# A change to a kernel

A Trainium2 kernel in raw Bass. Each change is traced through the code before it is run; then its result is given, and at the end why.

## The inputs

From the reference program:

~~~python
D_MODEL = 1024
BATCH = 1
SEQ = 256
DEPTH = 2
GRID_W = 64
CTX_LEN = 256
N_MIXERS = 2
POOL_WINDOWS = (2, 4, 8, 16)
POOL_GROUP = D_MODEL // len(POOL_WINDOWS)
DN_HEADS = 8
DN_DK = D_MODEL // DN_HEADS
DN_DV = D_MODEL // DN_HEADS
DN_CONV = 5
DN_CHUNK = 64
DN_HK = DN_HEADS * DN_DK
DN_HV = DN_HEADS * DN_DV
DN_PROJ = 2 * DN_HK + 2 * DN_HV + 4 * DN_HEADS
N_GROUPS = 4
EXPERTS_PER_GROUP = 4
N_EXPERTS = N_GROUPS * EXPERTS_PER_GROUP
TOP_K = 2
D_EXPERT = D_MODEL // 4
DEEPNORM_ALPHA = (2.0 * DEPTH) ** 0.25
DEEPNORM_BETA = (8.0 * DEPTH) ** -0.25
LN_EPS = 1e-5
N_POOL_LAYERS = (DEPTH + 1) // 2
N_DN_LAYERS = DEPTH // 2
kernel_name = "hybrid_pool_deltanet_moe_prefix_dit"
~~~

The reference program's inputs, by name, type and shape:

~~~text
x: float32 [1, 256, 1024]
c: float32 [1, 1024]
ctx: float32 [1, 256, 1024]
c_ctx: float32 [1024]
w_mod: float32 [2, 1024, 6144]
b_mod: float32 [2, 6144]
ln_g: float32 [2, 2, 1024]
ln_b: float32 [2, 2, 1024]
pool_w: float32 [1, 4, 256, 256]
pool_scale: float32 [1, 1024]
dn_w_in: float32 [1, 1024, 4128]
dn_conv: float32 [1, 5, 3072]
dn_a_log: float32 [1, 2, 8]
dn_dt_bias: float32 [1, 2, 8]
dn_norm: float32 [1, 128]
dn_w_out: float32 [1, 1024, 1024]
w_router: float32 [1024, 16]
b_router: float32 [16]
w_gate: float32 [2, 16, 1024, 256]
w_up: float32 [2, 16, 1024, 256]
w_down: float32 [2, 16, 256, 1024]
~~~

## The kernel

This version passes the check below. Parts that the changes do not touch are left out, as marked.

~~~python
import math
from contextlib import ExitStack
import concourse.bass as bass
from concourse import mybir
F32 = mybir.dt.float32
I32 = mybir.dt.int32
U32 = mybir.dt.uint32
ALU = mybir.AluOpType
ACT = mybir.ActivationFunctionType
AXX = mybir.AxisListType.X
P = 128
D = 1024
KD = D // P
SEQ = 256
CTX = 256
GRID_W = 64
DEPTH = 2
HALF = P // 2
MT = SEQ // HALF
XT = SEQ // P
N_GROUPS = 4
PER_GROUP = 4
N_EXPERTS = N_GROUPS * PER_GROUP
FE = D // 4
FC = FE // P
TILE = 64
TILES = 36
PAD = 8 * MT * P
EXPERT_SLOTS = 4
MAX_TILES = MT * P // TILE
WINDOWS = (2, 4, 8, 16)
NW = len(WINDOWS)
PG = D // NW
HEADS = 8
TAPS = 5
ALPHA = (2.0 * DEPTH) ** 0.25
LN_EPS = 1e-5
L2_EPS = 1e-6
BANK = 512
NCH = 6 * D // BANK
QUAD = 4
NQ = NCH // QUAD
SLOTS = 6
COL = P // QUAD
SHIFT1, SCALE1, GATE1, SHIFT2, SCALE2, GATE2 = range(6)
CONV_ROWS = TAPS * 3 * D // P
C_IDENT, C_ONES, C_UPPER, C_UPPER_IN, C_LOWER_IN, C_IOTA = 0, 3, 4, 5, 6, 7
C_NEG_F, C_NEG_B = 11, 12
C_LEVEL_F, C_LEVEL_B = 13, 20
C_SEL_MIX, C_SEL_LAT = 1, 2
C_SLOT = 27
N_CONST = 28
EARLY = 3 * P
LEVELS = 7
def declare(nc, ctx):
    class Names:
        pass
    m = Names()
    def sb(name, shape, dt=F32):
        return ctx.enter_context(nc.sbuf_tensor(name, shape, dt))
    m.const = sb("const", [P, N_CONST * P])
    m.x = sb("x_rows", [P, MT, D])
    m.h = sb("h_rows", [P, MT, D])
    m.hT = sb("h_cols", [P, KD, MT * P])
    m.mod = sb("modulation", [P, 6 * D])
    m.sums = sb("mod_sums", [P, 2, BANK])
    m.c_cols = sb("c_cols", [P, KD, COL])
    m.ln = sb("ln_vectors", [P, 2, D])
    m.ring = sb("weight_ring", [P, 6, 2048])
    m.arena = sb("arena", [P, 14336])
    m.c_rows = sb("c_rows", [2 * KD, P])
    m.c_silu = sb("c_silu", [2 * KD, P])
    m.small = sb("small", [P, 768])
    m.meta = sb("tile_counts", [P, 2 * N_EXPERTS + 1], I32)
    m.token_of = sb("token_of_slot", [TILE, TILES], U32)
    m.place_of = sb("place_of_slot", [P, TILES], U32)
    m.row_now = sb("row_now", [TILE, 2], U32)
    m.place_now = sb("place_now", [P, 2], U32)
    m.ps = ctx.enter_context(nc.psum_tensor("banks", [P, 8, BANK], F32))
    return m
def columns(m):
    class Names:
        pass
    v = Names()
    c = m.const
    v.ident = c[:, C_IDENT * P:(C_IDENT + 1) * P]
    v.spread = [c[:, i * P:(i + 1) * P] for i in (C_SEL_MIX, C_SEL_LAT)]
    v.ones = c[:, C_ONES * P:(C_ONES + 1) * P]
    v.upper = c[:, C_UPPER * P:(C_UPPER + 1) * P]
    v.upper_in = c[:, C_UPPER_IN * P:(C_UPPER_IN + 1) * P]
    v.lower_in = c[:, C_LOWER_IN * P:(C_LOWER_IN + 1) * P]
    a = m.arena
    v.pool_m = a[:, 0:8192].rearrange("p (w t n) -> p w t n", w=NW, t=MT)
    v.pool_w = a[:, 8192:10240].rearrange("p (w c n) -> p w c n", w=NW, c=PG // P)
    v.tmp = a[:, 10240:12288].rearrange("p (b n) -> p b n", b=2)
    v.pool_scale = a[:, 12288:13312]
    w = 3 * 2048
    v.rows_in = [a[0:TILE, w + u * D:w + (u + 1) * D] for u in range(2)]
    v.rows_flat = a[0:TILE, w + 2048:w + 3072]
    v.rows = v.rows_flat.rearrange("p (n k) -> p k n", k=KD)
    v.slots_T = a[:, w + 3072:w + 3584].rearrange("p (k n) -> p k n", k=KD)
    w += 3584 + 928
    v.silu = a[:, w:w + P]
    v.hid_rows = a[:, w + P:w + 2 * P]
    v.hidden = a[:, w + 2 * P:w + 3 * P].rearrange("p (f n) -> p f n", f=FC)
    v.y_tile = [a[:, w + 384 + u * BANK:w + 384 + (u + 1) * BANK] for u in range(2)]
    v.back = a[:, 0:8192].rearrange("p (t c n) -> p t c n", t=MT, c=2)
    r = 12288
    v.logits_T = a[0:N_EXPERTS, r:r + 512]
    v.lo_hot = a[:, r + 512:r + 1024].rearrange("p (j n) -> p j n", n=TILE)
    v.hi_hot = a[:, 10240:10240 + 288].rearrange("p (j n) -> p j n", n=TILES)
    v.dest = a[:, 10240 + 288:10240 + 352]
    v.masked = a[:, 10240 + 352:10240 + 416]
    r += 128
    v.over = a[0:N_EXPERTS, r + 1408:r + 1416]
    v.expert_tiles = a[0:N_EXPERTS, r + 1416:r + 1417]
    v.tiles_wide = a[0:N_EXPERTS, r + 1424:r + 1552]
    v.place = a[:, r + 1552:r + 1560]
    v.place_bits = a[:, r + 1664:r + 1664 + 24 + TILES + 4].bitcast(U32)
    v.place_parts = a[:, r + 1584:r + 1600]
    v.beaten = a[:, r + 1608:r + 1800]
    v.row_id = c[:, C_SLOT * P + TILE:C_SLOT * P + TILE + 2 * MT].rearrange("p (c t) -> p c t", c=2)
    v.half_id = c[:, C_SLOT * P + TILE + 2 * MT:C_SLOT * P + TILE + 2 * MT + 1]
    s = m.small
    v.w_router = s[:, 0:128].rearrange("p (k e) -> p k e", k=KD)
    v.b_router = s[:, 128:144]
    v.scores = s[:, 144:208]
    v.sel = s[:, 208:272]
    v.pairs = s[:, 272:368]
    v.combine = s[:, 368:432]
    v.hot = s[:, 432:496]
# ... lines 132 to 143 left out
class Layer:
    def __init__(self, n, tiles, x_tiles):
        self.n, self.tiles, self.x_tiles = n, tiles, x_tiles
        self.tag = f"moe{n}_"
        self.h_base = n * MT
        self.turn_base = 2 * n * MT
def build(nc, in_x, in_c, in_ctx, in_c_ctx, in_w_mod, in_b_mod,
# ... lines 151 to 154 left out
    with ExitStack() as ctx:
# ... lines 156 to 158 left out
        def s(name):
            if name not in sems:
                sems[name] = ctx.enter_context(nc.semaphore(name))
            return sems[name]
        L0 = Layer(0, MT, tuple(range(MT)))
        L1 = Layer(1, XT, (0, 2))
        LN_BASE = {"ln0a_": 0, "ln0b_": MT, "ln1a_": 2 * MT, "ln1b_": 2 * MT + XT}
        H_BASE = {"ln0a_": 0, "ln1a_": MT}
        block = ctx.enter_context(nc.Block())
        def mod_vec(which):
            return m.mod[:, which * D:(which + 1) * D]
        def mod_slot(n):
            return n % SLOTS if n < 5 * KD else 4 + n % 2
        def mod_loaded(n):
            slot = mod_slot(n)
            return f"mod_w{slot}", 16 * sum(1 for i in range(n + 1) if mod_slot(i) == slot)
        def mod_before(n):
            return max((i for i in range(n) if mod_slot(i) == mod_slot(n)), default=None)
        def sp_mod_bias(sp, q):
            layer, part = divmod(q, NQ)
            if q < 2:
                sp.wait_ge(s("sums_clear"), 1)
            else:
                sp.wait_ge(s("mod_spread"), QUAD * (q - 1))
            row = in_b_mod[layer].rearrange("(q j n) -> q j n", q=NQ, j=QUAD)
            for j in range(QUAD):
                sp.dma_start(m.sums[j * COL:j * COL + 2, q % 2, :], row[part, j].partition_broadcast(2)
                             ).then_inc(s(f"mod_b{q % 2}"), 16)
        def sp_mod(sp, q, k0=0, k1=KD):
            layer, part = divmod(q, NQ)
            src = in_w_mod[layer].rearrange("(k p) n -> k p n", p=P)
            for k in range(k0, k1):
                n = KD * q + k
                if mod_before(n) is not None:
                    sp.wait_ge(s("mod_mm"), mod_before(n) + 1)
                sp.dma_start(m.ring[:, mod_slot(n), :], src[k][:, part * QUAD * BANK:(part + 1) * QUAD * BANK]
                             ).then_inc(s(mod_loaded(n)[0]), 16)
                if k == 0:
                    sp_mod_bias(sp, q)
        def pe_mod(pe, q, k):
            n = KD * q + k
            if k == 0 and q > 0:
                pe.wait_ge(s("mod_summed"), q)
            pe.wait_ge(s(mod_loaded(n)[0]), mod_loaded(n)[1])
            w = m.ring[:, mod_slot(n), :].rearrange("p (j n) -> p j n", j=QUAD)
            for j in range(QUAD):
                mm = pe.matmul(m.ps[j * COL:(j + 1) * COL, 0, :], m.c_cols[:, k, :], w[:, j, :],
                               start=(k == 0), stop=(k == KD - 1))
            mm.then_inc(s("mod_mm"), 1)
        def pe_mod_spread(pe, q, which):
            pe.wait_ge(s("mod_summed"), q + 1)
            for j in range(QUAD):
                n = QUAD * q + j
                if n >= 2:
                    pe.wait_ge(s("mod_ready"), n - 1)
                rows = slice(j * COL, j * COL + 2)
                pe.matmul(m.ps[:, 1 + j % 2, :], v.spread[which][rows, :], m.sums[rows, q % 2, :], start=True, stop=True
                          ).then_inc(s("mod_spread"), 1)
        def dve_mod(dve, q):
            dve.wait_ge(s("mod_mm"), KD * (q + 1))
            dve.wait_ge(s(f"mod_b{q % 2}"), 16 * QUAD * (q // 2 + 1))
            dve.tensor_tensor(m.sums[:, q % 2, :], m.ps[:, 0, :], m.sums[:, q % 2, :], ALU.add).then_inc(s("mod_summed"), 1)
        def act_mod(act, q):
            for j in range(QUAD):
                n = QUAD * (q % NQ) + j
                act.wait_ge(s("mod_spread"), QUAD * q + j + 1)
                act.copy(m.mod[:, n * BANK:(n + 1) * BANK], m.ps[:, 1 + j % 2, :]).then_inc(s("mod_ready"), 1)
# ... lines 226 to 255 left out
        def dve_modulate(dve, tag, n, xt, ht, which):
            c = LN_BASE[tag] + n
            dve.wait_ge(s("ln_x"), c + 1)
            h = m.h[:, ht, :]
            hc = H_BASE[tag] + n
            dve.scalar_tensor_tensor(out=h, in0=mod_vec(which[1]), scalar=1.0, in1=m.x[:, xt, :],
                                     op0=ALU.add, op1=ALU.mult).then_inc(s("ln_h_scaled"), 1)
            dve.wait_ge(s("ln_h_scaled"), hc + 1)
            dve.tensor_tensor(h, h, mod_vec(which[0]), ALU.add).then_inc(s("ln_h"), 1)
        def act_norm(act, tag, n, xt):
            b = n % 2
            c = LN_BASE[tag] + n
            act.wait_ge(s("ln_var"), c + 1)
            act.activation(v.std[:, b:b + 1], v.mean_var[:, b, 1:2], ACT.Sqrt, bias=v.eps).then_inc(s("ln_std"), 1)
            act.wait_ge(s("ln_centre"), c + 1)
            act.activation(v.tmp[:, b, :], m.x[:, xt, :], ACT.Identity, bias=v.shift_ln[:, b:b + 1],
                           scale=v.rstd[:, b:b + 1]).then_inc(s("ln_normed"), 1)
# ... lines 273 to 285 left out
        def sp_expert(sp, L, e, slot):
            n = L.n * N_EXPERTS + e
            for a, w in ((0, w_gate_flat), (1, w_up_flat)):
                sp.dma_start(gate_up_flat[slot][:, a, :], w[bass.ds(n * D, D), :].rearrange("(p k) f -> p (k f)", p=P)
                             ).then_inc(s(f"expert_w{slot}"), 16)
            sp.dma_start(expert_down[slot], w_down_flat[bass.ds(n * FE, FE), :].rearrange("(c p) n -> p c n", p=P)
                         ).then_inc(s(f"expert_w{slot}"), 16)
        def expert_count(eng, e):
            nt = eng.value_load(m.meta[0:1, bass.ds(e, 1)], min_val=1, max_val=MAX_TILES)
            tb = eng.value_load(m.meta[0:1, bass.ds(e + N_EXPERTS, 1)], min_val=0, max_val=32)
            return nt, tb
        def tile_total(eng):
            return eng.value_load(m.meta[0:1, 2 * N_EXPERTS:2 * N_EXPERTS + 1], min_val=N_EXPERTS, max_val=32)
        def sp_moe_first(sp, L):
            for slot in range(2):
                sp_expert(sp, L, slot, slot)
        def sp_moe(sp, L):
            sp.wait_ge(s("h_stored"), 16 * (L.h_base + L.tiles))
            sp.wait_ge(s("router_mm"), 5 * L.n + 1)
            sp_expert(sp, L, 3, 3)
            sp.wait_ge(s("router_meta"), L.n + 1)
            with sp.Fori(0, N_EXPERTS // EXPERT_SLOTS - 1) as g:
                for slot in range(EXPERT_SLOTS):
                    e = EXPERT_SLOTS * g + slot
                    nt, tb = expert_count(sp, e)
                    sp.wait_ge(s(L.tag + "down"), tb + nt)
                    sp_expert(sp, L, e + EXPERT_SLOTS, slot)
        def pe_router(pe, L, beside=lambda: None):
            t_ = L.tag
            for n in range(2 * L.tiles):
                t, half = divmod(n, 2)
                if half == 0:
                    pe.wait_ge(s("ln_h"), L.h_base + t + 1)
                if n >= 2:
                    pe.wait_ge(s("router_hT"), L.turn_base + n - 1)
# ... lines 321 to 323 left out
                mm.then_inc(s("router_turned"), 1)
            pe.wait_ge(s("router_hT"), L.turn_base + 2 * L.tiles)
            pe.wait_ge(s("small_loads"), 32)
            for k in range(KD):
                mm = pe.matmul(m.ps[0:N_EXPERTS, 4, 0:L.tiles * P], v.w_router[:, k, :],
                               m.hT[:, k, 0:L.tiles * P], start=(k == 0), stop=(k == KD - 1))
            mm.then_inc(s("router_mm"), 1)
            pe.wait_ge(s("router_logits_T"), L.n + 1)
            for t in range(L.tiles):
                mm = pe.transpose(m.ps[:, 5, t * N_EXPERTS:(t + 1) * N_EXPERTS], v.logits_T[:, t * P:(t + 1) * P],
                                  v.ident[0:N_EXPERTS, 0:N_EXPERTS])
            mm.then_inc(s("router_mm"), 1)
            beside()
            T, E = L.tiles, N_EXPERTS
# ... lines 338 to 352 left out
            for j in range(2 * T):
                for h in range(2):
                    mm = pe.matmul(m.ps[h * TILE:(h + 1) * TILE, 5, 0:TILES], v.lo_hot[:, j, :], v.hi_hot[:, j, :],
                                   start=(j == 0), stop=(j == 2 * T - 1))
            mm.then_inc(s("router_mm"), 1)
        def act_router(act, L):
            t_ = L.tag
            for n in range(2 * L.tiles):
                t, half = divmod(n, 2)
                act.wait_ge(s("router_turned"), L.turn_base + n + 1)
                act.copy(m.hT[:, 4 * half:4 * half + 4, t * P:(t + 1) * P],
                         m.ps[:, 6 + n % 2, :].rearrange("p (k n) -> p k n", k=4)).then_inc(s("router_hT"), 1)
            act.wait_ge(s("router_mm"), 5 * L.n + 1)
            act.copy(v.logits_T[:, 0:L.tiles * P], m.ps[0:N_EXPERTS, 4, 0:L.tiles * P]).then_inc(s("router_logits_T"), 1)
            act.wait_ge(s("router_mm"), 5 * L.n + 2)
            act.activation(v.scores[:, 0:L.tiles * N_EXPERTS], m.ps[:, 5, 0:L.tiles * N_EXPERTS],
                           ACT.Sigmoid).then_inc(s("router_scores"), 1)
        route_steps = [0]
        def dve_router(dve, L):
            t_ = L.tag
            T, E, G, Q = L.tiles, N_EXPERTS, N_GROUPS, PER_GROUP
            def did(ins):
                route_steps[0] += 1
                ins.then_inc(s("route_step"), 1)
                return route_steps[0]
            def need(n):
                dve.wait_ge(s("route_step"), n)
# ... lines 380 to 385 left out
            need(did(dve.tensor_tensor(sel.rearrange("p (t e) -> p t e", t=T), scores.rearrange("p (t e) -> p t e", t=T),
                                       v.b_router.unsqueeze(1).to_broadcast([P, T, E]), ALU.add)))
            pairs = v.pairs[:, 0:T * G * 6].rearrange("p (a q) -> p a q", q=6)
            at = 0
            for d in range(1, Q):
                n = did(dve.tensor_tensor(pairs[:, :, at:at + Q - d], by_group[:, :, 0:Q - d], by_group[:, :, d:Q], ALU.add))
                at += Q - d
            gsum = v.group_sum[:, 0:T * G]
            gsum3 = gsum.rearrange("p (t g) -> p t g", t=T)
# ... lines 395 to 399 left out
            def compare(d):
                did(dve.tensor_tensor(beaten[:, :, d:Q, d - 1], by_group[:, :, 0:Q - d], by_group[:, :, d:Q], ALU.is_ge))
                return did(dve.tensor_tensor(beaten[:, :, 0:Q - d, 3 - d], by_group[:, :, 0:Q - d], by_group[:, :, d:Q], ALU.is_lt))
            need(n)
            n = did(dve.tensor_reduce(gsum, pairs, AXX, ALU.max))
            compare(1)
            need(n)
# ... lines 407 to 427 left out
            dve.wait_ge(s("router_mm"), 5 * L.n + 3)
            need(did(dve.tensor_scalar(v.over, v.const_iota[0:E, TILE - 1:8 * TILE:TILE], m.ps[0:E, 5, T * E:T * E + 1], None,
                                       ALU.is_lt)))
            need(did(dve.tensor_reduce(v.expert_tiles, v.over, AXX, ALU.add)))
# ... lines 432 to 439 left out
            need(did(dve.tensor_copy(m.meta[:, :], m.ps[:, 4, T * E:T * E + 2 * E + 1])))
            need(did(dve.tensor_scalar(odd, total, 1, None, ALU.bitwise_and)))
            did(dve.tensor_tensor(total, total, odd, ALU.add))
            need(did(dve.tensor_tensor(m.meta[:, E - 1:E], m.meta[:, E - 1:E], odd, ALU.add)))
            dve.sem_inc(s("router_meta"), 1)
            dest = v.dest[:, 0:T * E]
            dest3 = dest.rearrange("p (t e) -> p t e", t=T)
            need(did(dve.tensor_scalar(dest, m.ps[:, 4, 0:T * E], 1.0, None, ALU.add)))
            need(did(dve.scalar_tensor_tensor(
                out=dest3, in0=m.ps[:, 4, T * E + E:T * E + 2 * E].unsqueeze(1).to_broadcast([P, T, E]), scalar=float(TILE),
                in1=dest3, op0=ALU.mult, op1=ALU.add)))
            need(did(dve.tensor_tensor(dest, dest, hot, ALU.mult)))
            place = v.place[:, 0:2 * T]
            did(dve.tensor_reduce(place[:, T:2 * T], dest3, AXX, ALU.max))
            need(did(dve.tensor_reduce(place[:, 0:T], dest3, AXX, ALU.add)))
            need(did(dve.tensor_tensor(place[:, 0:T], place[:, 0:T], place[:, T:2 * T], ALU.subtract)))
            slot_of = v.place_bits[:, 16:16 + 2 * T]
            need(did(dve.tensor_scalar(slot_of, place, -1.0, None, ALU.add)))
            hi, lo = v.place_bits[:, 0:2 * T], v.place_bits[:, 8:8 + 2 * T]
            did(dve.tensor_scalar(hi, slot_of, 6, None, ALU.logical_shift_right))
            need(did(dve.tensor_scalar(lo, slot_of, TILE - 1, None, ALU.bitwise_and)))
            hi_f, lo_f = v.place_parts[:, 0:2 * T], v.place_parts[:, 8:8 + 2 * T]
            did(dve.tensor_copy(hi_f, hi))
            need(did(dve.tensor_copy(lo_f, lo)))
            lo_hot, hi_hot = v.lo_hot[:, 0:2 * T, :], v.hi_hot[:, 0:2 * T, :]
            n = did(dve.scalar_tensor_tensor(
                out=hi_hot, in0=v.const_iota[:, 0:TILES].unsqueeze(1).to_broadcast([P, 2 * T, TILES]), scalar=-1.0,
                in1=hi_f.unsqueeze(2).to_broadcast([P, 2 * T, TILES]), op0=ALU.add, op1=ALU.is_equal))
            did(dve.scalar_tensor_tensor(
                out=lo_hot, in0=v.const_iota[:, 0:TILE].unsqueeze(1).to_broadcast([P, 2 * T, TILE]), scalar=-1.0,
                in1=lo_f.unsqueeze(2).to_broadcast([P, 2 * T, TILE]), op0=ALU.add, op1=ALU.is_equal))
            need(n)
            for c in range(2):
                ids = hi_hot[:, c * T:(c + 1) * T, :]
                n = did(dve.tensor_tensor(ids, ids, v.row_id[:, c, 0:T].unsqueeze(2).to_broadcast([P, T, TILES]), ALU.mult))
            need(n)
            dve.sem_inc(s("router_places"), 1)
            for c in range(2):
                masked = v.masked[:, 0:T * E].rearrange("p (t e) -> p t e", t=T)
                need(did(dve.tensor_tensor(masked, dest3, place[:, c * T:(c + 1) * T].unsqueeze(2).to_broadcast([P, T, E]),
                                           ALU.is_equal)))
                need(did(dve.tensor_tensor(masked, masked, comb3, ALU.mult)))
                ins = dve.tensor_reduce(v.weights[:, c, 0:T], masked, AXX, ALU.add)
                if c == 0:
                    need(did(ins))
                    dve.wait_ge(s("router_mm"), 5 * L.n + 5)
                    table = v.place_bits[0:TILE, 24:24 + TILES]
                    need(did(dve.tensor_scalar(table, m.ps[0:TILE, 5, 0:TILES], float(PAD), None, ALU.add)))
                    dve.tensor_scalar(m.row_now[:, :], table[:, 0:2], MT * P - 1, None, ALU.bitwise_and
                                      ).then_inc(s("router_table"), 1)
                    dve.tensor_scalar(m.token_of[:, :], table, MT * P - 1, None, ALU.bitwise_and).then_inc(s("router_table"), 1)
                    dve.tensor_scalar(m.place_of[:, :], m.ps[:, 5, 0:TILES], 2.0, v.half_id, ALU.mult, ALU.add
                                      ).then_inc(s("router_table"), 1)
                else:
                    ins.then_inc(s("router_weights"), 1)
        h_dram = nc.dram_tensor("h_of_tokens", (MT * P, D), F32).ap()
        y_dram = nc.dram_tensor("y_of_tokens", (2 * MT * P, D), F32).ap()
        y_halves = y_dram.rearrange("r (h n) -> (r h) n", h=2)
        B_GU, B_HID, B_TURN, B_DOWN = 0, 2, 6, 7
        def pe_moe(pe, L):
            t_ = L.tag
            def turn(k0, k1):
                for k in range(k0, k1):
                    mm = pe.transpose(m.ps[:, B_TURN, k * TILE:(k + 1) * TILE], v.rows[:, k, :], v.ident[0:TILE, 0:TILE])
                return mm
            def column_half(bank, h):
                return m.ps[h * TILE:(h + 1) * TILE, bank, :]
            pe.wait_ge(s(t_ + "rows_copied"), 1)
            turn(0, KD).then_inc(s("turned_first"), 1)
            pe.wait_ge(s("router_meta"), L.n + 1)
            nt, tb = expert_count(pe, 0)
            for e in range(N_EXPERTS):
                slot = e % EXPERT_SLOTS
                w_gu, w_d = expert_gate_up[slot], expert_down[slot]
                with pe.Fori(0, nt) as i:
                    q = tb + i
                    pe.wait_ge(s(f"expert_w{slot}"), 48 * (e // EXPERT_SLOTS) + 48 * (EXPERT_SLOTS * L.n + 1))
                    pe.wait_ge(s(t_ + "slots_T"), q + 1)
                    pe.wait_ge(s(t_ + "rows_copied"), q + 2)
                    for k in range(KD):
                        for h in range(2):
                            mm = pe.matmul(column_half(B_GU, h)[:, 0:2 * P], v.slots_T[:, k, :], w_gu[:, :, k, h * P:(h + 1) * P],
                                           start=(k == 0), stop=(k == KD - 1))
                    mm.then_inc(s(t_ + "gate_up"), 1)
                    if e + 1 < N_EXPERTS:
                        after = expert_count(pe, e + 1)
                    turn(0, KD // 2)
                    pe.wait_ge(s(t_ + "hid_rows"), q + 1)
                    pe.transpose(m.ps[:, B_HID, 0:P], v.hid_rows, v.ident).then_inc(s(t_ + "hid_turned"), 1)
# ... lines 529 to 536 left out
        def act_moe(act, L):
            t_ = L.tag
            act.activation(m.c_silu[:, :], m.c_rows[:, :], ACT.Silu)
            def copied(u):
                act.copy(v.rows_flat, v.rows_in[u]).then_inc(s(t_ + "rows_copied"), 1)
            def tile(j, u, first=False):
                q = 2 * j + u
                act.wait_ge(s(t_ + "gate_up"), q + 1)
                act.activation(v.silu, m.ps[:, B_GU, 0:P], ACT.Silu).then_inc(s(t_ + "silu"), 1)
                act.wait_ge(s(t_ + "turned"), q + 1)
                act.wait_ge(s(t_ + f"rows{u}"), 16 * j + 32)
                copied(u)
                act.wait_ge(s(t_ + "down"), q + 1)
                if not first:
                    act.wait_ge(s(t_ + f"y_stored{u}"), 16 * j)
                act.copy(v.y_tile[u], m.ps[:, B_DOWN, :]).then_inc(s(t_ + f"y_tile{u}"), 1)
            act.wait_ge(s(t_ + "rows0"), 16)
            copied(0)
            act.wait_ge(s("turned_first"), L.n + 1)
            act.wait_ge(s(t_ + "rows1"), 16)
            copied(1)
            act.wait_ge(s("router_meta"), L.n + 1)
            pairs = tile_total(act) // 2
            tile(0, 0, True)
            tile(0, 1, True)
            with act.Fori(1, pairs) as j:
                tile(j, 0)
                tile(j, 1)
        def dve_moe(dve, L):
            t_ = L.tag
            def turned():
                dve.tensor_copy(v.slots_T, m.ps[:, B_TURN, :].rearrange("p (k n) -> p k n", k=KD)).then_inc(s(t_ + "slots_T"), 1)
            dve.wait_ge(s("turned_first"), L.n + 1)
            turned()
            with dve.Fori(0, tile_total(dve)) as q:
                dve.wait_ge(s(t_ + "silu"), q + 1)
                dve.tensor_tensor(v.hid_rows, v.silu, m.ps[:, B_GU, P:2 * P], ALU.mult).then_inc(s(t_ + "hid_rows"), 1)
                dve.wait_ge(s(t_ + "hid_turned"), q + 1)
                dve.tensor_copy(v.hidden.rearrange("p f n -> p (f n)"), m.ps[:, B_HID, 0:P]).then_inc(s(t_ + "hidden"), 1)
                dve.wait_ge(s(t_ + "turned"), q + 1)
                turned()
        def pool_moe(pool, L):
            t_ = L.tag
            for t in range(L.tiles):
                pool.wait_ge(s("ln_h"), L.h_base + t + 1)
                pool.dma_start(h_dram[t * P:(t + 1) * P, :], m.h[:, t, :]).then_inc(s("h_stored"), 16)
            pool.wait_ge(s("router_table"), 3 * L.n + 3)
            def rows(u):
                pool.indirect_dma_start(v.rows_in[u], None, h_dram, bass.IndirectOffsetOnAxis(m.row_now[:, u:u + 1], 0)
                                        ).then_inc(s(t_ + f"rows{u}"), 16)
            pool.wait_ge(s("h_stored"), 16 * (L.h_base + L.tiles))
            rows(0)
            rows(1)
            pool.wait_ge(s("router_meta"), L.n + 1)
            pairs = tile_total(pool) // 2
            last_row = pool.to_reg(4 * MT * P - 1)
            def pair(j, first=False):
                for u in range(2):
                    pool.wait_ge(s(t_ + "rows_copied"), 2 * j + u - 1)
                    pool.tensor_copy(m.row_now[:, u:u + 1], m.token_of[:, bass.ds(2 * j + u, 1)]).then_inc(s(t_ + f"row_now{u}"), 1)
                    pool.wait_ge(s("h_stored"), 16 * (L.h_base + L.tiles))
                    pool.wait_ge(s(t_ + f"row_now{u}"), j)
                    rows(u)
                    if not first:
                        pool.wait_ge(s(t_ + f"y_stored{u}"), 16 * j - 16)
                    pool.tensor_copy(m.place_now[:, u:u + 1], m.place_of[:, bass.ds(2 * j + u - 2, 1)]
                                     ).then_inc(s(t_ + f"place_now{u}"), 1)
                    pool.wait_ge(s("router_table"), 3 * L.n + 3)
                    pool.wait_ge(s(t_ + f"place_now{u}"), j)
                    pool.wait_ge(s(t_ + f"y_tile{u}"), j)
                    pool.indirect_dma_start(y_halves, bass.IndirectOffsetOnAxis(m.place_now[:, u:u + 1], 0), v.y_tile[u], None,
                                            bounds_check=last_row, oob_is_err=False).then_inc(s(t_ + f"y_stored{u}"), 16)
            pair(1, True)
            with pool.Fori(2, pairs + 1) as j:
                pair(j)
        def sp_back(sp, L):
            pairs = tile_total(sp) // 2
            for u in range(2):
                sp.wait_ge(s(L.tag + f"y_stored{u}"), 16 * pairs)
            for t in range(L.tiles):
                if t >= 2:
                    sp.wait_ge(s("y_weighted"), L.h_base + t - 1)
                for c in range(2):
                    row = (c * MT + t) * P
                    sp.dma_start(v.back[:, t, c, :], y_dram[row:row + P, :]).then_inc(s(f"y_back{t % 2}"), 16)
        def act_back(act, L, t):
            act.wait_ge(s("router_weights"), L.n + 1)
            act.wait_ge(s(f"y_back{t % 2}"), 32 * (2 * L.n + t // 2 + 1))
            act.activation(v.back[:, t, 0, :], v.back[:, t, 0, :], ACT.Identity, scale=v.weights[:, 0, t:t + 1]
                           ).then_inc(s("y_weighted"), 1)
        def act_moe_norms(act, L, tag):
            act_back(act, L, 0)
            for t in range(L.tiles):
                if t + 1 < L.tiles:
                    act_back(act, L, t + 1)
                act_norm(act, tag, t, L.x_tiles[t])
        def dve_back(dve, L, t):
            n = L.h_base + t + 1
            y = v.back[:, t, 0, :]
            dve.wait_ge(s("y_weighted"), n)
            dve.scalar_tensor_tensor(out=y, in0=v.back[:, t, 1, :], scalar=v.weights[:, 1, t:t + 1], in1=y, op0=ALU.mult,
                                     op1=ALU.add).then_inc(s("y_mixed"), 1)
            dve.wait_ge(s("y_mixed"), n)
        def pe_pool(pe, beside, between, after):
            for c in range(KD):
                if c == 0:
                    pe.wait_ge(s("in0_h"), MT)
                    pe.wait_ge(s("pool_m"), 16)
                if c >= 2:
                    pe.wait_ge(s("pooled_T"), c - 1)
                for t in range(MT):
                    mm = pe.matmul(m.ps[:, 3 + c % 2, :], m.h[:, t, c * P:(c + 1) * P], v.pool_m[:, c * P // PG, t, :],
                                   start=(t == 0), stop=(t == MT - 1))
                mm.then_inc(s("pooled"), 1)
                beside(c)
            between()
            pe.wait_ge(s("pooled_T"), KD)
            pe.wait_ge(s("pool_vectors"), 32)
            for t in range(MT):
                if t >= 2:
# ... lines 657 to 664 left out
        def act_pool(act):
            for c in range(KD):
                act.wait_ge(s("pooled"), c + 1)
                act.copy(m.hT[:, c, :], m.ps[:, 3 + c % 2, :]).then_inc(s("pooled_T"), 1)
        def pool_y(t):
            return m.ps[:, 3 + 2 * (t % 2):5 + 2 * (t % 2), :].rearrange("p a n -> p (a n)")
        TT = (CTX + SEQ) // P
        CT = CTX // P
        ORDER = ((0, 1, 2, 3), (1, 0, 3, 2))
        a = m.arena
        at = [0]
        def take(n, shape=None, **kw):
            r = a[:, at[0]:at[0] + n]
            at[0] += n
            return r.rearrange(shape, **kw) if shape else r
        norm_g = take(128)
        taps = take(128)
        w_ab = take(256, "p (k n) -> p k n", k=KD)
        NV = 2 * HEADS
# ... lines 684 to 697 left out
        NBT = [take(512, "p (t n) -> p t n", t=TT) for _ in range(2)]
        QK = [take(256, "p (t n) -> p t n", t=XT) for _ in range(2)]
# ... lines 700 to 708 left out
        o_ss, o_rs = take(2), take(2)
        assert at[0] <= 13312, at[0]
        X = [take(512, "p (t n) -> p t n", t=TT) for _ in range(2)]
        assert at[0] <= 14336, at[0]
        conv_rows = k_rows.rearrange("p t n -> p (t n)")[0:CONV_ROWS, 0:P]
        abT = exp_q.rearrange("p d n -> p (d n)")[0:2 * NV, :]
# ... lines 715 to 717 left out
        gc_dram = nc.dram_tensor("decay_rows", (TT * NV, P), F32).ap()
# ... lines 719 to 721 left out
        def vec(x, t, d, h):
            return x[:, bass.ds(t * NV + d * HEADS + h, 1)]
        def vecs(x, d, h):
            return x.rearrange("p (t c) -> p t c", t=TT)[:, :, bass.ds(d * HEADS + h, 1)].to_broadcast([P, TT, P])
        def marks(keys):
            return {k: n + 1 for n, k in enumerate(keys)}
        DIRS = (0, 1)
        LAST = LEVELS - 1
        RP = marks([(k, st, d) for st in range(TT) for k in ("kS", "v", "S") for d in DIRS
                    if not (k == "kS" and st == 0) and not (k == "S" and st == TT - 1)])
        RD = marks([(k, st, d) for st in range(TT) for ks in (("r",), ("vd", "vn"), ("S",)) for d in DIRS for k in ks
                    if not (k == "r" and st == 0) and not (k in ("vd", "S") and st == TT - 1)
                    and not (k == "vn" and st < CT)])
        def bank(n):
            return m.ps[:, n, :]
        def bank4(n):
            return m.ps[:, n, :].rearrange("p (t n) -> p t n", t=TT)
        def P_bank(d):
            return 3 * d
        def act_dn_small(act):
            act.dma_start(conv_rows, in_dn_conv[0].rearrange("j (c n) -> (j c) n", n=P)).then_inc(s("dn_small"), 16)
            act.dma_start(w_ab, in_dn_w_in[0].rearrange("(k p) n -> p k n", p=P)[:, :, 4 * D:4 * D + 2 * NV]
                         ).then_inc(s("dn_small"), 16)
            act.dma_start(dt_b, in_dn_dt_bias[0].rearrange("d h -> (d h)").partition_broadcast(P)).then_inc(s("dn_small"), 16)
            act.dma_start(a_neg, in_dn_a_log[0].rearrange("d h -> (d h)").partition_broadcast(P)).then_inc(s("dn_small"), 16)
            act.dma_start(norm_g, in_dn_norm[0].partition_broadcast(P)).then_inc(s("dn_small"), 16)
        def sp_head(sp, h, b):
            w = in_dn_w_in[0].rearrange("(k p) n -> p k n", p=P)
            for j, c in enumerate((1, 2, 0, 3)):
                sp.dma_start(head_w[b][:, j, :, :], w[:, :, bass.ds(c * D + h * P, P)]).then_inc(s(f"head_w{b}"), 16)
        SIDE = {"k_rows": (6, 0), "k+": (6, 1), "out-": (6, 2), "q+": (6, 3), "k_norm+": (6, 4),
                "q_norm+": (6, 5), "kk+": (6, 6), "v_rows": (7, 0), "v+": (7, 1), "z+": (7, 2), "qk+": (7, 3)}
        SIDE6, SIDE7 = 7, 4
        AHEAD6, AHEAD7 = 5, 3
        AHEAD = {"k+": 0, "v+": 0, "q+": 1, "z+": 1, "k_norm+": 2, "q_norm+": 3, "kk+": 4, "qk+": 2}
        SETUP = -1
        def side(key, h, use=None):
            b, n = SIDE[key]
            if isinstance(h, int) and h == SETUP:
                return b, AHEAD[key]
            per, ahead = (SIDE6, AHEAD6) if b == 6 else (SIDE7, AHEAD7)
            return b, per * h + ahead + (n if use is None else use)
        def side_free(pe, key, h, use=None):
            b, n = side(key, h, use)
            if not (isinstance(n, int) and n == 0):
                pe.wait_ge(s(f"side{b}_read"), n)
        def side_made(mm, key, h):
            mm.then_inc(s(f"side{side(key, h)[0]}_mm"), 1)
        def side_wait(eng, key, h, use=None):
            b, n = side(key, h, use)
            eng.wait_ge(s(f"side{b}_mm"), n + 1)
        def side_done(ins, key, h):
            ins.then_inc(s(f"side{side(key, h)[0]}_read"), 1)
        PROJ = ("k+", "v+", "q+", "z+")
# ... lines 776 to 806 left out
        def conv_out(j, b):
            return (kT[b], vT, qT[b])[j]
        def dve_conv(dve, h, b, j):
# ... lines 810 to 817 left out
            for c in range(TAPS):
                tap = taps[:, bass.ds(h + (c * 3 * HEADS + chunk), 1)]
                src = pad[j][:, :, c:c + SEQ]
                if c == 0:
# ... lines 822 to 826 left out
        def act_conv(act, h, b, j):
            act.wait_ge(s("conv_step"), 3 * TAPS * (h + 1) + TAPS * (j + 1))
            act.activation(conv_out(j, b), conv_out(j, b), ACT.Silu).then_inc(s("conv_silu"), 1)
        def pool_square(pool, h, b, j, first=False):
            pool.wait_ge(s("conv_silu"), 3 * (h + 1) + (1, 0, 3)[j])
            if not (isinstance(h, int) and h == SETUP):
                side_wait(pool, ("k_norm+", None, "q_norm+")[j], SETUP if first else h - 1)
            src, dst = ((kT[b], k_square), None, (qT[b], q_square))[j]
            pool.tensor_tensor(dst, src, src, ALU.mult).then_inc(s("squares"), 1)
        def pe_norm(pe, h, j):
            key = ("k_norm+", None, "q_norm+")[j]
            side_free(pe, key, h)
            pe.wait_ge(s("squares"), 2 * (h + 1) + 1 + j // 2)
            src, n = ((k_square, 512), None, (q_square, 256))[j]
            side_made(pe.matmul(bank(6)[:, 0:n], v.ones, src, start=True, stop=True), key, h)
        def act_norm_root(act, h, j):
            key = ("k_norm+", None, "q_norm+")[j]
            side_wait(act, key, h)
            if j == 2:
                act.wait_ge(s("k_normed"), h + 2)
            elif not (isinstance(h, int) and h == SETUP):
                act.wait_ge(s("q_normed"), h + 1)
            n = 512 if j == 0 else 256
            side_done(act.activation(norm[:, 0:n], bank(6)[:, 0:n], ACT.Sqrt, bias=v.l2_eps), key, h)
# ... lines 851 to 863 left out
        def sp_along(sp, h):
            if not (isinstance(h, int) and h == SETUP):
                sp.wait_ge(s("decay_exp"), 2 * (h + 1))
                sp.wait_ge(s("exp_q"), h + 1)
            rows = gc_dram.rearrange("(t d h) n -> h d t n", t=TT, d=2)[bass.ds(h + 1, 1)]
            for d in DIRS:
                sp.dma_start(along[:, d], rows[0, d].partition_broadcast(P)).then_inc(s("along"), 16)
        def dve_decay(dve, h):
            dve.wait_ge(s("along"), 32 * (h + 1) + 32)
            for d in DIRS:
                neg = m.const[:, (C_NEG_F + d) * P:(C_NEG_F + d + 1) * P].unsqueeze(1).to_broadcast([P, TT, P])
                dve.tensor_tensor(decay[d], along[:, d], neg, ALU.add).then_inc(s("decay_step"), 1)
            for d in DIRS:
                dve.wait_ge(s("decay_step"), 2 * (h + 1) + d + 1)
                dve.tensor_tensor(decay[d], decay[d], vecs(gc, d, h + 1), ALU.subtract).then_inc(s("decay_exp"), 1)
        def act_decay(act, h):
            act.wait_ge(s("along"), 32 * (h + 1) + 32)
            if not (isinstance(h, int) and h == SETUP):
                act.wait_ge(s("q_dec"), 2 * (h + 1))
            act.activation(exp_q.rearrange("p d (t n) -> p d t n", t=XT), along[:, :, CT:TT, :], ACT.Exp
                           ).then_inc(s("exp_q"), 1)
            for d in DIRS:
                act.wait_ge(s("decay_exp"), 2 * (h + 1) + d + 1)
                act.activation(decay[d], decay[d], ACT.Exp).then_inc(s("decay"), 1)
# ... lines 888 to 902 left out
        def dve_nbt(dve, h, d):
            side_wait(dve, "kk+", h)
            dve.wait_ge(s("decay"), 2 * (h + 1) + d + 1)
            ins = dve.tensor_tensor(NBT[d], decay[d], bank4(6), ALU.mult)
            if d == 0:
                ins.then_inc(s("nbt_step"), 1)
                dve.wait_ge(s("nbt_step"), h + 2)
            else:
                side_done(ins, "kk+", h)
                bk, n_side = side("kk+", h)
                dve.wait_ge(s(f"side{bk}_read"), n_side + 1)
            dve.tensor_tensor(NBT[d], NBT[d], vecs(beta, d, h + 1), ALU.mult).then_inc(s("nbt"), 1)
        def dve_queries(dve, h, b, first):
            side_wait(dve, "qk+", SETUP if first else h - 1)
            if not first:
                dve.wait_ge(s("o_done"), h)
            for d in DIRS:
                ins = dve.tensor_tensor(QK[d], decay[d][:, CT:TT, :],
                                        bank(7)[:, 0:SEQ].rearrange("p (t n) -> p t n", t=XT), ALU.mult)
            side_done(ins, "qk+", h)
            dve.wait_ge(s("exp_q"), h + 1)
            dve.wait_ge(s("q_normed"), h + 1)
            for d in DIRS:
                dve.tensor_tensor(qT_dec[d], qT[b], exp_q[:, d, :], ALU.mult).then_inc(s("q_dec"), 1)
        def pe_rows(pe, h, b, j):
            key = ("k_rows", "v_rows")[j]
            side_free(pe, key, h)
            if j == 1:
                pe.wait_ge(s("conv_silu"), 3 * h + 2)
            for t in range(TT):
                mm = pe.transpose(bank(6 + j)[:, t * P:(t + 1) * P], (kT[b], vT)[j][:, t * P:(t + 1) * P], v.ident)
            side_made(mm, key, h)
        def act_rows(act, h, j):
            key = ("k_rows", "v_rows")[j]
            side_wait(act, key, h)
            side_done(act.copy((k_rows, v_rows)[j], bank4(6 + j)), key, h)
        def pool_gate(pool, h, first):
            bk, n = side("z+", SETUP if first else h - 1)
            pool.wait_ge(s(f"side{bk}_read"), n + 1)
            if not first:
                pool.wait_ge(s("o_gated"), h)
            pool.tensor_tensor(z_gate, z_silu, norm_g.unsqueeze(1).to_broadcast([P, XT, P]), ALU.mult
                               ).then_inc(s("z_gate"), 1)
        def pe_inverse(pe, h, fill):
            def turn(n, d):
                pe.wait_ge(s("inv_x"), 2 * LEVELS * h + 2 * n + d + 1)
                for t in range(TT):
                    mm = pe.transpose(bank(P_bank(d) + 2)[:, t * P:(t + 1) * P], X[d][:, t, :], v.ident)
                mm.then_inc(s("inv_turned"), 1)
# ... lines 952 to 976 left out
        def act_inverse(act, h, fill):
            for n in range(LAST):
                for d in DIRS:
                    act.wait_ge(s("inv_turned"), 2 * LAST * h + 2 * n + d + 1)
                    act.copy(XTr[d], bank4(P_bank(d) + 2)).then_inc(s("inv_xt"), 1)
                fill(n)
# ... lines 983 to 1063 left out
        def act_output_rows(act, h):
            act.wait_ge(s("o_done"), h + 1)
            act.copy(o_rows, m.ps[:, 4:6, 0:P]).then_inc(s("o_rows"), 1)
        def act_output_std(act, h):
            act.wait_ge(s("o_squares"), h + 1)
            act.activation(o_ss, o_ss, ACT.Sqrt, bias=v.l2_eps, scale=1.0 / P).then_inc(s("o_std"), 1)
        def dve_output_squares(dve, h):
            dve.wait_ge(s("o_rows"), h + 1)
            dve.tensor_tensor(square, o_rows, o_rows, ALU.mult).then_inc(s("o_step"), 1)
            dve.wait_ge(s("o_step"), 3 * h + 1)
            dve.tensor_reduce(o_ss, square, AXX, ALU.add).then_inc(s("o_squares"), 1)
        def dve_output(dve, h):
            dve.wait_ge(s("o_std"), h + 1)
            dve.reciprocal(o_rs, o_ss).then_inc(s("o_step"), 1)
            dve.wait_ge(s("o_step"), 3 * h + 2)
            dve.tensor_tensor(o_rows, o_rows, o_rs.unsqueeze(2).to_broadcast([P, XT, P]), ALU.mult
                              ).then_inc(s("o_step"), 1)
            dve.wait_ge(s("o_step"), 3 * h + 3)
            dve.wait_ge(s("z_gate"), h + 1)
            dve.tensor_tensor(o_rows, o_rows, z_gate, ALU.mult).then_inc(s("o_gated"), 1)
        def pe_output(pe, h, use=None):
            side_free(pe, "out-", h, use)
            pe.wait_ge(s("o_gated"), h)
            for t in range(XT):
                mm = pe.transpose(bank(6)[:, t * P:(t + 1) * P], o_rows[:, t, :], v.ident)
            side_made(mm, "out-", h)
        def act_output(act, h, use=None):
            side_wait(act, "out-", h, use)
            side_done(act.copy(oT[:, bass.ds(h - 1, 1), :].rearrange("p a n -> p (a n)"), bank(6)[:, 0:SEQ]),
                      "out-", h)
        def pe_head(pe, h, b, first=False, last=False):
            def beside(n):
# ... lines 1096 to 1107 left out
                if n == 2:
                    if first:
                        pe.sem_inc(s("side6_mm"), 1)
                    else:
                        pe_output(pe, h)
# ... lines 1113 to 1120 left out
        def act_head(act, h, b, first=False, last=False):
            act_rows(act, h, 0)
            def beside(n):
# ... lines 1124 to 1133 left out
                if n == 1:
                    act_conv(act, h, 1 - b, 0)
                    if first:
                        act.wait_ge(s("side6_mm"), side("out-", h)[1] + 1)
                        act.sem_inc(s("side6_read"), 1)
                    else:
                        act_output(act, h)
# ... lines 1141 to 1177 left out
        def pool_head(pool, h, b, first=False, last=False):
            pool_gate(pool, h, first)
            if not last:
                pool_square(pool, h, 1 - b, 0, first)
                pool_square(pool, h, 1 - b, 2, first)
        def heads(eng, one):
            one(eng, 0, 0, first=True)
            with eng.Fori(0, (HEADS - 2) // 2) as i:
                one(eng, 2 * i + 1, 1)
                one(eng, 2 * i + 2, 0)
            one(eng, HEADS - 1, 1, last=True)
# ... lines 1189 to 1210 left out
        def pe_dn_cumulate(pe):
            pe.wait_ge(s("dn_gates"), 2)
            W = TT * NV
            pe.matmul(bank(3)[:, 0:W], v.upper_in, gate_a, start=True, stop=True)
            pe.matmul(bank(3)[:, W:2 * W], v.lower_in, gate_a, start=True, stop=True)
            pe.matmul(bank(3)[:, 2 * W:3 * W], v.ones, gate_a, start=True, stop=True).then_inc(s("dn_setup_mm"), 1)
            pe.wait_ge(s("dn_gates"), 3)
            pe.wait_ge(s("dn_setup_rows"), 1)
            pe.transpose(bank(5)[0:W, 0:P], gc, v.ident).then_inc(s("dn_setup_mm"), 1)
        def pe_dn_first(pe, beside):
            for j in range(4):
                pe_project(pe, SETUP, 0, j)
                beside(j)
            for j in (0, 2):
                pe_norm(pe, SETUP, j)
            for j in range(2):
                pe_products(pe, SETUP, 0, j)
# ... lines 1228 to 1249 left out
        def act_dn_exps(act):
            act.wait_ge(s("dn_setup_mm"), 5)
            act.copy(gcT, bank(5)[0:TT * NV, 0:P]).then_inc(s("dn_setup_rows"), 1)
            act.activation(neg_eg, gc, ACT.Exp).then_inc(s("exps"), 1)
            act.activation(g_last, total, ACT.Exp).then_inc(s("exps"), 1)
            act.activation(bdec, bdec, ACT.Exp).then_inc(s("exps"), 1)
        def act_dn_first(act):
            act_project(act, SETUP, 0)
            for j in range(3):
                act_project(act, SETUP, j + 1)
                act_conv(act, SETUP, 0, j)
            for j in (0, 2):
                act_norm_root(act, SETUP, j)
            act_decay(act, SETUP)
        def dve_dn_setup(dve):
# ... lines 1265 to 1267 left out
            def then(ins):
                n[0] += 1
                ins.then_inc(s("dn_step"), 1)
                dve.wait_ge(s("dn_step"), n[0])
# ... lines 1272 to 1282 left out
            W = TT * NV
# ... lines 1284 to 1302 left out
        def pe_dn_out(pe):
            pe.wait_ge(s("w_out"), 32)
            pe.wait_ge(s("side6_read"), SIDE6 * (HEADS - 1) + AHEAD6 + 3)
            for t in range(XT):
                for half in range(2):
                    for h in range(HEADS):
                        mm = pe.matmul(bank(2 * t + half), oT[:, h, t * P:(t + 1) * P],
                                       w_out[h // 4][:, h % 4, half * BANK:(half + 1) * BANK],
                                       start=(h == 0), stop=(h == HEADS - 1))
                mm.then_inc(s("dn_y"), 1)
        def dn_y(t):
            return m.ps[:, 2 * t:2 * t + 2, :].rearrange("p a n -> p (a n)")
        def ln_loads(act, layer, sub):
            act.dma_start(m.ln[:, 0, :], in_ln_g[layer, sub].partition_broadcast(P)).then_inc(s("ln_vec"), 16)
            act.dma_start(m.ln[:, 1, :], in_ln_b[layer, sub].partition_broadcast(P)).then_inc(s("ln_vec"), 16)
# ... lines 1318 to 1367 left out
        def _(pool):
            pool_moe(pool, L0)
            pool.wait_ge(s("dn_gates"), 3)
            pool.wait_ge(s("x_moved"), 32)
            pool_square(pool, SETUP, 0, 0)
            pool_square(pool, SETUP, 0, 2)
            heads(pool, pool_head)
            pool_moe(pool, L1)
# ... lines 1376 to 1454 left out
            def first_h(tag, biased):
                dve.wait_ge(s("mod_ready"), biased)
                for t in range(MT):
                    h = m.h[:, t, :]
                    dve.scalar_tensor_tensor(out=h, in0=mod_vec(SCALE1), scalar=1.0, in1=m.x[:, t, :],
                                             op0=ALU.add, op1=ALU.mult).then_inc(s(tag + "scaled"), 1)
                    dve.wait_ge(s(tag + "scaled"), t + 1)
                    dve.tensor_tensor(h, h, mod_vec(SHIFT1), ALU.add).then_inc(s(tag + "h"), 1)
# ... lines 1463 to 1504 left out
def constants():
    import numpy as np
    i, j = np.arange(P)[:, None], np.arange(P)[None, :]
    c = np.zeros((P, N_CONST * P), np.float32)
    def put(at, value):
        c[:, at * P:at * P + value.shape[1]] = value
    put(C_IDENT, i == j)
    put(C_SEL_MIX, i % COL == np.where(j < HALF, 0, 1))
# ... lines 1513 to 1516 left out
    put(C_LOWER_IN, i >= j)
    ids = C_SLOT * P + TILE
    c[:, ids:ids + 2 * MT] = i + P * np.arange(2 * MT)[None, :] - PAD
    c[:, ids + 2 * MT] = 2 * PAD + (np.arange(P) >= TILE)
    put(C_IOTA, np.tile(np.arange(1, MT * P + 1), (P, 1)))
    put(C_NEG_F, np.where(i <= j, 0.0, -1e30))
# ... lines 1523 to 1528 left out
    def box(n, k):
        b = np.zeros((n, n))
        for t in range(n):
            lo, hi = max(t - k // 2, 0), min(t + k - k // 2, n)
            b[t, lo:hi] = 1.0 / (hi - lo)
        return b
# ... lines 1535 to 1547 left out
_INS = ["x", "c", "ctx", "c_ctx", "w_mod", "b_mod", "ln_g", "ln_b", "pool_w", "pool_scale", "dn_w_in", "dn_conv",
        "dn_a_log", "dn_dt_bias", "dn_norm", "dn_w_out", "w_router", "b_router", "w_gate", "w_up", "w_down"]
def kernel(**inputs):
# ... lines 1551 to 1557 left out
    for name, a in given:
        a = _np.ascontiguousarray(a)
        arrays[f"in_{name}_dram"] = a
        args.append(nc.dram_tensor(f"in_{name}_dram", a.shape, F32, kind="ExternalInput").ap())
    args.append(nc.dram_tensor("out_dram", (1, SEQ, D), F32, kind="ExternalOutput").ap())
# ... lines 1563 to 1565 left out
~~~

## The check

Each version is built for the chip and then run in the instruction-level simulator with its race detector on. The run must end, and the outputs must be finite and agree with the reference within bounds. A version can fail by a data race, a semaphore race, a deadlock, NaN or inf, wrong values, a read of memory that it has not written, or a refusal by the build. The simulator fills memory that was never written with NaN and refuses most reads of bytes that still belong to an earlier tile.

## Change 1, to the kernel above

~~~diff
--- before.py
+++ after.py
@@ -74,7 +74,7 @@
     m.meta = sb("tile_counts", [P, 2 * N_EXPERTS + 1], I32)
     m.token_of = sb("token_of_slot", [TILE, TILES], U32)
     m.place_of = sb("place_of_slot", [P, TILES], U32)
-    m.row_now = sb("row_now", [TILE, 2], U32)
+    m.row_now = sb("row_now", [TILE, 4], U32)
     m.place_now = sb("place_now", [P, 2], U32)
     m.ps = ctx.enter_context(nc.psum_tensor("banks", [P, 8, BANK], F32))
     return m
@@ -485,7 +485,7 @@
                     dve.wait_ge(s("router_mm"), 5 * L.n + 5)
                     table = v.place_bits[0:TILE, 24:24 + TILES]
                     need(did(dve.tensor_scalar(table, m.ps[0:TILE, 5, 0:TILES], float(PAD), None, ALU.add)))
-                    dve.tensor_scalar(m.row_now[:, :], table[:, 0:2], MT * P - 1, None, ALU.bitwise_and
+                    dve.tensor_scalar(m.row_now[:, :], table[:, 0:4], MT * P - 1, None, ALU.bitwise_and
                                       ).then_inc(s("router_table"), 1)
                     dve.tensor_scalar(m.token_of[:, :], table, MT * P - 1, None, ALU.bitwise_and).then_inc(s("router_table"), 1)
                     dve.tensor_scalar(m.place_of[:, :], m.ps[:, 5, 0:TILES], 2.0, v.half_id, ALU.mult, ALU.add
@@ -581,22 +581,20 @@
                 pool.wait_ge(s("ln_h"), L.h_base + t + 1)
                 pool.dma_start(h_dram[t * P:(t + 1) * P, :], m.h[:, t, :]).then_inc(s("h_stored"), 16)
             pool.wait_ge(s("router_table"), 3 * L.n + 3)
-            def rows(u):
-                pool.indirect_dma_start(v.rows_in[u], None, h_dram, bass.IndirectOffsetOnAxis(m.row_now[:, u:u + 1], 0)
+            def rows(u, at):
+                pool.indirect_dma_start(v.rows_in[u], None, h_dram, bass.IndirectOffsetOnAxis(m.row_now[:, at:at + 1], 0)
                                         ).then_inc(s(t_ + f"rows{u}"), 16)
             pool.wait_ge(s("h_stored"), 16 * (L.h_base + L.tiles))
-            rows(0)
-            rows(1)
+            for u in range(2):
+                rows(u, u)
+            for u in range(2):
+                pool.wait_ge(s(t_ + "rows_copied"), u + 1)
+                rows(u, 2 + u)
             pool.wait_ge(s("router_meta"), L.n + 1)
             pairs = tile_total(pool) // 2
             last_row = pool.to_reg(4 * MT * P - 1)
             def pair(j, first=False):
                 for u in range(2):
-                    pool.wait_ge(s(t_ + "rows_copied"), 2 * j + u - 1)
-                    pool.tensor_copy(m.row_now[:, u:u + 1], m.token_of[:, bass.ds(2 * j + u, 1)]).then_inc(s(t_ + f"row_now{u}"), 1)
-                    pool.wait_ge(s("h_stored"), 16 * (L.h_base + L.tiles))
-                    pool.wait_ge(s(t_ + f"row_now{u}"), j)
-                    rows(u)
                     if not first:
                         pool.wait_ge(s(t_ + f"y_stored{u}"), 16 * j - 16)
                     pool.tensor_copy(m.place_now[:, u:u + 1], m.place_of[:, bass.ds(2 * j + u - 2, 1)]
@@ -606,6 +604,12 @@
                     pool.wait_ge(s(t_ + f"y_tile{u}"), j)
                     pool.indirect_dma_start(y_halves, bass.IndirectOffsetOnAxis(m.place_now[:, u:u + 1], 0), v.y_tile[u], None,
                                             bounds_check=last_row, oob_is_err=False).then_inc(s(t_ + f"y_stored{u}"), 16)
+                    pool.wait_ge(s(t_ + "rows_copied"), 2 * j + u + 1)
+                    pool.tensor_copy(m.row_now[:, u:u + 1], m.token_of[:, bass.ds(2 * j + u + 2, 1)]
+                                     ).then_inc(s(t_ + f"row_now{u}"), 1)
+                    pool.wait_ge(s("h_stored"), 16 * (L.h_base + L.tiles))
+                    pool.wait_ge(s(t_ + f"row_now{u}"), j)
+                    rows(u, u)
             pair(1, True)
             with pool.Fori(2, pairs + 1) as j:
                 pair(j)
~~~

### Trace

1. Diff, hunk by hunk.
 - `row_now` grows from `[TILE, 2]` to `[TILE, 4]` U32 (8 more bytes per partition).
 - The DVE seed of `row_now` takes `table[:, 0:4]` instead of `table[:, 0:2]`; it still increments `router_table` once.
 - `rows(u)` becomes `rows(u, at)`: buffer `v.rows_in[u]`, index column `at`, semaphore `rows{u}`.
 - The prologue gathers columns 0, 1, then 2, 3 behind `rows_copied` >= u + 1.
 - In `pair`, the block that waits on `rows_copied`, copies `token_of`, waits on `h_stored` and `row_now{u}`, and gathers leaves the top.
 - The same block is put after the y store, with `rows_copied` >= 2j+u+1 and column 2j+u+2.

2. Seed width. `table = v.place_bits[0:TILE, 24:24 + TILES]` is 36 columns wide and fully written by the preceding `need(did(...))`. A read of `[:, 0:4]` is covered. The output is 64 partitions by 4, matching the new tensor. Pool waits on `router_table` >= 3n+3 before the first gather, so columns 2 and 3 are written by then. Dtype and engine are unchanged. This closes on those lines.

3. Gather counts per `u`. Before: one prologue gather plus one per pair, so pairs+1. After: two prologue gathers plus one per pair, so pairs+2. ACT consumes one in the prologue (`rows{u}` >= 16) and one per `tile(j, u)` with `act.wait_ge(s(t_ + f"rows{u}"), 16 * j + 32)`. With j running 0 to pairs-1 the highest wait is 16(pairs+1). The last gather of each `u` brings the semaphore to 16(pairs+2), a value for which ACT never waits. Where this leads is followed in step 7.

4. Do the first trips hang? Gathers 1 bring `rows0` and `rows1` to 16. ACT `copied(0)` makes `rows_copied` 1; PE turns and raises `turned_first`; ACT `copied(1)` makes it 2. Pool passes >= 1 and >= 2 and issues columns 2 and 3, giving 32 and 32. In `tile(0,0)` ACT needs `rows0` >= 32, which is already issued, then `copied` makes 3, and `y_tile0` becomes 1. Pool's `pair(1)`, u=0: it waits `place_now0` >= 1 and `y_tile0` >= 1, stores y, then waits `rows_copied` >= 3, already met, and gathers column 4. For u=1: `y_tile1` >= 1 needs `rows1` >= 32, already issued; then `rows_copied` >= 4 and column 5. `tile(1,0)` waits `rows0` >= 48, posted by the column 4 gather. No cycle.
 PE asks `rows_copied` >= q+2: at q=0 that is 2, and at q=1 it is 3, both reachable. Part of `pe_moe` is left out, but its printed waits are untouched.

5. Middle and last trips. For pairs = 10, trip j=5, u=0: `y_tile0` >= 5 comes from `tile(4,0)`, whose copy made `rows_copied` 2+9 = 11; the wait is 2·5+0+1 = 11. Column 12 is gathered, and consumed by `tile(5,0)` at `rows0` >= 112; gathers so far are 2+5 = 7, so 112. It agrees. Trip j=10, u=1: the wait is 22, and the total of copies is 2+20 = 22, so it is met. Column 23 is gathered. With the largest total, pairs = 16, the last column is 2·16+1+2 = 35, inside the 36 columns of `token_of`. The index is legal on real trips. Values in unused columns come from `bitwise_and` with 511, so they name rows inside `h_dram`.

6. Can two gathers of one `u` share a semaphore count, or is a buffer overwritten too early? Gather 2 of u=0 follows `rows_copied` >= 1, which follows gather 1's full 16. Gather j+2 follows the copy in `tile(j-1,u)`, which itself waited for gather j+1. So only one is in flight per `u` and its predecessor has been read. The overwrite of `row_now[:, u]` at j comes after the same copy; for j=1, gather 1 (the reader of that column) has landed. `row_now{u}` counts one per pair and the wait is j. It closes within the loop.
 The `place_now` path keeps its waits: the `y_stored{u}` wait of 16j-16 is still ahead of the overwrite, and `place_now{u}` >= j is ahead of its use.

7. Who waits for the extra gathers once the loop ends? In layer 0, after pair `pairs`, two gathers into `rows_in[0]` and `rows_in[1]` are outstanding. Addresses: `w = 3 * 2048` is 6144, so `rows_in[0]` is `a[0:64, 6144:7168]` and `rows_in[1]` is `a[0:64, 7168:8192]`. `v.back = a[:, 0:8192]` reshaped (t, c, n) puts `back[:, 3, 0, :]` at 6144:7168 and `back[:, 3, 1, :]` at 7168:8192. Layer 0 has `tiles` = MT = 4, so t=3 is loaded.
 `sp_back` waits `y_stored{u}` >= 16·pairs, and for t=3 also `y_weighted` >= 2, then writes `v.back[:, 3, c, :]` by DMA.

8. Does `y_stored` cover the gathers? In the original order each pair's gather came before, and ACT's wait on its `rows{u}` preceded the `y_tile{u}` copy, hence the y store. Now the final y store for u=1 is issued before the final gather for u=1, so its completion implies nothing about that gather. The final gather for u=0 is issued before the u=1 y store on the same Pool queue, but the Trainium skill's DMA page says that DMAs on one queue or engine are not ordered in completion and that only the completion semaphore gives ordering. `y_weighted` >= 2 comes from ACT scaling `back` tiles 0 and 1 after `y_back` loads, again with no link to `rows{u}`. On the printed Pool lines after `pool_moe(pool, L0)` come waits on `dn_gates` and `x_moved`, and none on `rows{u}`. SP's t=3 DMA therefore writes the same 64 partitions and columns as an unawaited gather: write against write in SBUF.
 If the gather landed late, `back` would hold rows of h in place of y, so the values would be at risk as well.

9. Other ends of the same gathers. They read `h_dram`, which layer 1's Pool stores rewrite at `h_dram[t * P:(t + 1) * P, :]`, and index `row_now`, which layer 1's DVE seed rewrites. Neither has a wait on the layer 0 `rows{u}`. These come later than `sp_back`. In layer 1 `tiles` = 2, so `back` spans only 0:4096 and misses `rows_in`; that end is harmless.

10. Weighing. Counts, indices, first reads and loop progress all hold, so a hang, an unwritten read or wrong rows is not expected from the pipeline itself. The surplus last gather of each buffer in layer 0 has no waiter, and the load of `back` tile 3 lands on its bytes. The missing order exists on every schedule, whatever the tile total. The forecast is a report of a data race on the arena between the last `rows_in` gather and `sp_back`'s DMA.

Verdict before the run: it fails with a data race (chance of passing: 5 in 100).

### Result

The version failed with a data race.

~~~text
RaceCondition: Single-core race (core 0)
WRITE(arena) without proper synchronization with prior op WRITE(arena) that updates moe0_rows1 to 224, but this WRITE only waited on moe0_rows1 >= 208. Both are SDMA packets (numbered per (queue, engine) ring, over the whole run, in the order their producers registered them): prior is packets on SWDGE queue 0 (qPoolDynamic) engines 0,1,2,3,4,5,6,7,8,9,10,11,12,13,14,15 (#55 on engine 0); current is packets on HWDGE queue of SP (qSPDynamicHW) engines 0,1,2,3,4,5,6,7,8,9,10,11,12,13,14,15 (#108 on engine 0): different DMA queues, and nothing but a waited semaphore orders packets across queues. R [cut]
Prior Instruction I-901 :  PL DMACopy out=[dt.float32@arena_set+7168:[[14336, 64], [1, 1024]]] in=[dt.float32@h_of_tokens_set:[[1024, 512], [1, 1024]], dt.uint32@row_now_set+1:[[4, 64], [1, 1]], R[Pool_last_index_899]] queue=qPoolDynamic mode=Copy oob_is_err=True cce_op=AluOpType.bypass single_packet=False ant_dge_precooked=False  update:S[moe0_rows1]+=16
Current Instruction I-383 :  SP DMACopy out=[dt.float32@arena_set+7168:[[14336, 128], [1, 1024]]] in=[dt.float32@y_of_tokens_set+917504:[[1024, 128], [1, 1024]]] queue=qSPDynamicHW mode=Copy oob_is_err=True cce_op=AluOpType.bypass single_packet=False ant_dge_precooked=True  update:S[y_back1]+=16
~~~

## Trying a fix

Steps 7 and 8 found it: `I-901` is the surplus u=1 gather, raising `moe0_rows1` to 224; `I-383`, the `back[:, 3, 1, :]` load, is ordered only after 208. `sp_back` must await `16 * pairs + 32` on both `rows{u}`, which also orders step 9's rewrites. The message is cut.

~~~diff
--- before.py
+++ after.py
@@ -618,4 +618,5 @@
             for u in range(2):
                 sp.wait_ge(s(L.tag + f"y_stored{u}"), 16 * pairs)
+                sp.wait_ge(s(L.tag + f"rows{u}"), 16 * pairs + 32)
             for t in range(L.tiles):
                 if t >= 2:
~~~

Each `rows{u}` gets exactly `pairs` + 2 gathers, so the full count is reached without any action of SP and no hang follows. Every load of `back` then follows both last gathers, and layer 1's rewrites of `row_now` and `h_dram` follow through `y_back`, `y_weighted` and `ln_h`. The risk is a second fault in left-out lines, such as an arena writer not ordered after `sp_back`; that seems small. Chance of passing: 90 in 100.

The patched version passed the check.

The pass confirms that the two `rows{u}` waits close the race. The patch is a cure, not run on a chip, and keeps the prefetch. It gives up some overlap: loads for t = 0 to 2 wait too, though only t = 3 shares bytes with `rows_in`. A version that waits only there was not run. "must await" is too strong for `rows0`: the full `y_stored1` count already covers the last u=0 gather, as the hindsight shows. "without any action of SP" is false: `pe_moe` waits for `expert_w{slot}`, which SP's loads raise. No hang follows all the same, since the `y_stored{u}` counts already imply the last `rows_copied` count for which the gathers wait. The forecast's chain to layer 1 guesses at left-out lines.

## Why change 1 failed

The deciding rule is in the message: only a waited semaphore orders packets across queues. The Trainium skill's page "DMA: Bandwidth & Descriptors" agrees. In the passing kernel the last gather came before the y store, and ACT waited for it before `y_tile{u}`, so `y_stored{u}` covered it. A chip is exposed too: a gather landing late would leave h rows in the y data. How often that happens was not run.

The trace in hindsight. The forecast was right. Step 7 decided it, with the overlap of `rows_in` and `back[:, 3]`; step 3 had the surplus gather and the unawaited 16(pairs + 2), which is 224 at pairs = 12.

Step 8 is false for u=0: "only the completion semaphore gives ordering" was used to leave that gather open. It precedes the u=1 y store on the Pool queue, and the skill page says that a semaphore increment lands after every earlier write of its SDMA engine, with all 16 engines posting on SWDGE. Full `y_stored1` therefore covers its data; the message names only `rows1`, although SP issues the load over `rows_in[0]` first. Step 10 repeats the error where it counts the last gather of each buffer as missing an order.

The layer 1 doubts in step 9 were never reached in the failing run, and the patched version passed with no race reported there. That pass also bears out the progress and index checks of steps 4 to 6.

To carry over. When a prefetch is moved one trip deeper and so runs past the last consumer, compare the final issued semaphore count with the highest awaited count, then look for who next reads or writes that buffer's bytes, under any name, or rewrites what the prefetch reads, and ask whether another awaited count already covers it.
